# A change to a kernel

A Trainium2 kernel in Tile. Each change is traced through the code before it is run; then its result is given, and at the end why.

## The inputs

From the reference program:

~~~python
D_MODEL = 1024
BATCH = 1
SEQ = 128
DEPTH = 2
DEC_BATCH = 1
DEC_SEQ = 512
PAST_LEN = 128
GRID_W = 64
ATTN_BLOCK = 128
WINDOW = 128
SGU_CHUNK = 128
RET_CHUNK = 128
HEAD_DIM = 64
GROUP_WIDTH = D_MODEL // 4
A_HEADS = GROUP_WIDTH // HEAD_DIM
A_KV_HEADS = A_HEADS // 2
A_GROUP = A_HEADS // A_KV_HEADS
B_HEADS = 4
B_HEAD_DIM = GROUP_WIDTH // B_HEADS
C_HEADS = 4
C_HEAD_DIM = GROUP_WIDTH // C_HEADS
D_GROUPS = 4
D_GROUP_DIM = GROUP_WIDTH // D_GROUPS
POOL_WINDOWS = (2, 4, 8, 16)
D_FF = 2816
CONV_W = 3
ROPE_BASE = 10000.0
LN_EPS = 1e-5
NEG_INF = -1e30
SPLIT_SIZES = (GROUP_WIDTH, A_KV_HEADS * HEAD_DIM, A_KV_HEADS * HEAD_DIM,
               GROUP_WIDTH, GROUP_WIDTH,
               GROUP_WIDTH, GROUP_WIDTH, GROUP_WIDTH, GROUP_WIDTH, GROUP_WIDTH,
               GROUP_WIDTH)
IN_WIDTH = sum(SPLIT_SIZES)
kernel_name = "hybrid_prefix_diffusion_step"
F32 = jnp.float32
_first_inputs = setup_inputs
_narrow_inputs = setup_inputs
~~~

The reference program's inputs, by name, type and shape:

~~~text
x_prompt: float32 [1, 128, 1024]
x_sample: float32 [1, 512, 1024]
cache_attn_k: float32 [1, 2, 128, 2, 64]
cache_attn_v: float32 [1, 2, 128, 2, 64]
state_ret: float32 [1, 2, 2, 4, 64, 64]
c: float32 [1, 1024]
c_ctx: float32 [1024]
w_ada: float32 [2, 1024, 6144]
b_ada: float32 [2, 6144]
w_in: float32 [2, 1024, 2560]
w_out: float32 [2, 1024, 1024]
attn_sink: float32 [2, 4]
sgu_norm_w: float32 [2, 256]
sgu_norm_b: float32 [2, 256]
sgu_ws: float32 [2, 4, 128, 128]
sgu_bs: float32 [2, 4, 128]
ret_decay: float32 [2, 2, 4]
ret_gn_w: float32 [2, 2, 256]
pool_w: float32 [2, 4, 64, 64]
pool_scale: float32 [2, 256]
ffn_up: float32 [2, 1024, 5632]
ffn_conv_w: float32 [2, 3, 5632]
ffn_conv_b: float32 [2, 5632]
ffn_down: float32 [2, 2816, 1024]
ln_w: float32 [2, 2, 1024]
ln_b: float32 [2, 2, 1024]
~~~

## The kernel

This version passes the check below. Parts that the changes do not touch are left out, as marked.

~~~python
import math
from contextlib import ExitStack
import concourse.bass as bass
import concourse.tile as tile
from concourse import mybir
from concourse._compat import with_exitstack
F32 = mybir.dt.float32
F32R = mybir.dt.float32r
AF = mybir.ActivationFunctionType
ALU = mybir.AluOpType
AX = mybir.AxisListType
P = 128
D = 1024
KD = D // P
DEPTH = 2
NLAT = 512
DFF = 2816
KF = DFF // P
HD = 64
EPS = 1e-5
ALPHA = (2.0 * DEPTH) ** 0.25
SPLITS = (256, 128, 128, 256, 256, 256, 256, 256, 256, 256, 256)
OFFS = [sum(SPLITS[:i]) for i in range(len(SPLITS))]
O_QA, O_KA, O_VA, O_UB, O_VB, O_QC, O_KC, O_VC, O_GF, O_GB, O_PD = OFFS
POOL_WINDOWS = (2, 4, 8, 16)
W = 642
NT = 5
SPLIT_COL = 386
UW = 664
C_ID, C_BD, C_MASK, C_RELF, C_TRIF, C_RELB, C_TRIB = 0, 128, 256, 768, 896, 1024, 1152
C_IQ, C_KC, C_COS, C_SIN, C_PF = 1280, 1536, 1538, 2050, 2562
C_N = 2594
def tcol(t):
    return 0 if t == 0 else 130 + (t - 1) * P
def cond_of(t):
    return 0 if t == 0 else 1
def make_consts():
    import numpy as np
    f32 = np.float32
    c = np.zeros((P, C_N), f32)
    i = np.arange(P)
    c[:, C_ID:C_ID + P] = np.eye(P, dtype=f32)
    c[:, C_BD:C_BD + P] = np.where(i[:, None] // HD == i[None, :] // HD, f32(1.0 / HD), f32(0))
    c[:, C_MASK:C_MASK + P] = np.where(i[None, :] >= i[:, None], f32(0), f32(-1e30))
    c[:, C_MASK + 3 * P:C_MASK + 4 * P] = np.where(i[None, :] <= i[:, None], f32(0), f32(-1e30))
    rel = (i[None, :] - i[:, None]).astype(f32)
    c[:, C_RELF:C_RELF + P] = np.maximum(rel, 0)
    c[:, C_TRIF:C_TRIF + P] = np.where(rel >= 0, f32(0.125), f32(0))
    c[:, C_RELB:C_RELB + P] = np.maximum(-rel, 0)
    c[:, C_TRIB:C_TRIB + P] = np.where(rel <= 0, f32(0.125), f32(0))
    c[:, C_IQ:C_IQ + P] = (i + 1).astype(f32)[None, :]
    c[:, C_IQ + P:C_IQ + 2 * P] = (P - i).astype(f32)[None, :]
    c[:, C_KC] = (P - 1 - i).astype(f32)
    c[:, C_KC + 1] = i.astype(f32)
    half = HD // 2
    freqs = (f32(10000.0) ** (-np.arange(0, half, 2, dtype=f32) / f32(half))).astype(f32)
    t = np.arange(NLAT)
    for p in range(P):
        d = p % HD
        pos = (t // 64 if d < half else t % 64).astype(f32)
        ang = (pos * freqs[d % 16]).astype(f32)
        c[p, C_COS:C_COS + NLAT] = np.cos(ang).astype(f32)
        s = np.sin(ang).astype(f32)
        c[p, C_SIN:C_SIN + NLAT] = -s if (d % half) < 16 else s
    for g, win in enumerate(POOL_WINDOWS):
        n = P
        tt = np.arange(n)
        cnt = np.minimum(tt + win // 2, n) - np.maximum(tt - win // 2, 0)
        fac = (f32(win) / cnt.astype(f32)).astype(f32)
        rows = slice((g % 2) * HD, (g % 2) * HD + HD)
        b = C_PF + (g // 2) * 16
        c[rows, b:b + 8] = fac[:8][None, :]
        c[rows, b + 8:b + 16] = fac[-8:][None, :]
    return c
@with_exitstack
def kernel_body(
    ctx, tc, x_prompt, x_sample, cache_k, cache_v, state_ret, c_lat, c_ctx,
    w_ada, b_ada, w_in, w_out, attn_sink, sgu_nw, sgu_nb, sgu_ws, sgu_bs, ret_decay, ret_gn_w,
    pool_w, pool_scale, ffn_up, ffn_conv_w, ffn_conv_b, ffn_down, ln_w, ln_b, consts,
    y_prompt, y_sample, new_k, new_v, new_s,
):
    nc = tc.nc
    V, S, G, T = nc.vector, nc.scalar, nc.gpsimd, nc.tensor
    load, side = nc.sync.dma_start, nc.scalar.dma_start
    NW, NU = 12, 24
    one = ctx.enter_context(tc.tile_pool(name="one", bufs=1))
    par = ctx.enter_context(tc.tile_pool(name="par", bufs=2))
    stg = ctx.enter_context(tc.tile_pool(name="stg", bufs=2))
    wp = ctx.enter_context(tc.tile_pool(name="wp", bufs=NW))
    up = ctx.enter_context(tc.tile_pool(name="up", bufs=NU))
    sm = ctx.enter_context(tc.tile_pool(name="sm", bufs=8))
    pp = ctx.enter_context(tc.tile_pool(name="pp", bufs=8, space=bass.MemoryType.PSUM))
    drm = ctx.enter_context(tc.tile_pool(name="drm", bufs=2, space=bass.MemoryType.DRAM))
    cnt = [0]
    def nm(p):
        cnt[0] += 1
        return f"{p}{cnt[0]}"
    def unit(shape, name="u"):
        u = up.tile([P, UW], F32, tag="u", name=nm(name))[:, 0:math.prod(shape[1:])]
        if len(shape) == 3:
            u = u.rearrange("p (a b) -> p a b", b=shape[2])
        elif len(shape) == 4:
            u = u.rearrange("p (a b c) -> p a b c", b=shape[2], c=shape[3])
        return u
    def small(n, name="s"):
        return sm.tile([P, n], F32, tag=f"s{n}", name=nm(name))
    def bank(n=512, name="m"):
        return pp.tile([P, 512], F32, tag="m", name=nm(name))[:, 0:n]
    ident = one.tile([P, P], F32, name="ident")
    bd = one.tile([P, P], F32, name="bd")
    epsb = one.tile([P, 1], F32, name="epsb")
    mhalf = one.tile([P, 4], F32, name="mhalf")
    zero = one.tile([P, 2 * KD], F32, name="zero")
    hh = one.tile([P, KD, W], F32R, name="hh")
    hl = one.tile([P, KD, W], F32R, name="hl")
    y8 = one.tile([P, KD, W], F32, name="y8")
    cs = one.tile([P, KD, 2], F32, name="cs")
    scT = one.tile([P, KD, 32], F32, name="scT")
    hhf = hh.bitcast(F32)
    side(out=cs[:, :, 0], in_=c_ctx.rearrange("(p k) -> p k", k=KD))
    side(out=cs[:, :, 1], in_=c_lat[0].rearrange("(p k) -> p k", k=KD))
    side(out=ident, in_=consts[:, C_ID:C_ID + P])
    V.memset(scT, 0.0)
    V.memset(epsb, EPS)
    V.memset(mhalf, -0.5)
    V.memset(zero, 0.0)
    S.activation(out=scT[:, :, 0:2], in_=cs, func=AF.Silu)
    for h in (hh, hl):
        V.tensor_copy(out=h[:, :, 128:130], in_=zero.rearrange("p (k c) -> p k c", c=2))
    class Cols:
        n = 2
        def __init__(self, src, c0, regroup=False):
            self.src, self.c0, self.regroup = src, c0, regroup
        def dma(self):
            self.st = stg.tile([P, KD, 256], F32, tag="st", name=nm("st"))
            load(out=self.st, in_=self.src[:, self.c0:self.c0 + 256].rearrange("(k p) c -> p k c", p=P))
        def view(self, u):
            if self.regroup:
                v = self.st.rearrange("p k (kv g d) -> p k kv g d", kv=2, g=2)[:, :, :, u, :]
                return v, (KD, P), lambda w: w.rearrange("p k (kv d) -> p k kv d", kv=2)
            return self.st[:, :, u * P:(u + 1) * P], (KD, P), None
    class Vals(Cols):
        def view(self, u):
            return self.st[:, 4 * u:4 * u + 4, :], (4, 256), None
    class Rows:
        def __init__(self, chunks):
            self.chunks, self.n = chunks, len(chunks) // 2
        def dma(self):
            self.st = stg.tile([P, 4, 512], F32, tag="st", name=nm("st"))
            for j, pieces in enumerate(self.chunks):
                for p0, p1, ap in pieces:
                    load(out=self.st[p0:p1, j, :], in_=ap)
        def view(self, u):
            return self.st[:, 2 * u:2 * u + 2, :], (2, 512), None
    class AdaStage:
        n = 0
        def __init__(self, l, b, k):
            self.l, self.b, self.k = l, b, k
        def dma(self):
            self.st = stg.tile([P, 4, 512], F32, tag="st", name=nm("st"))
            wv = w_ada[self.l].rearrange("(p k) (j n) -> k p j n", k=KD, n=512)
            load(out=self.st, in_=wv[self.k][:, 4 * self.b:4 * self.b + 4, :])
    def split(view, shape, sub, eng):
        wh = wp.tile([P] + list(shape), F32R, tag="w", name=nm("wh"))
        wl = wp.tile([P] + list(shape), F32R, tag="w", name=nm("wl"))
        oh, of, ol = wh, wh.bitcast(F32), wl
        if sub is not None:
            oh, of, ol = sub(oh), sub(of), sub(ol)
        S.activation(out=oh, in_=view, func=AF.Copy)
        eng.tensor_tensor(out=ol, in0=view, in1=of, op=ALU.subtract)
        return wh, wl
    class Stream:
        NB = 2
        def __init__(self):
            self.stages, self.i_dma, self.i_split, self.u_split = [], 0, 0, 0
            self.ready, self.live, self.ada = [], 0, {}
            self.pool_share = 0
        def add(self, *st):
            self.stages += st
        def start(self):
            while self.i_dma < min(self.NB, len(self.stages)):
                self.stages[self.i_dma].dma()
                self.i_dma += 1
        def _done(self):
            if self.i_dma < len(self.stages):
                self.stages[self.i_dma].dma()
                self.i_dma += 1
        def advance(self, limit=99):
            while self.i_split < len(self.stages) and limit > 0:
                st = self.stages[self.i_split]
                if self.i_split >= self.i_dma:
                    break
                if isinstance(st, AdaStage):
                    ada_step(st)
                    self.i_split += 1
                    self._done()
                    limit -= 1
                    continue
                if self.live >= NW // 2:
                    break
                self.cnt = getattr(self, "cnt", 0) + 1
                eng = G if self.pool_share and self.cnt % self.pool_share == 0 else V
                self.ready.append(split(*st.view(self.u_split), eng))
                self.live += 1
                limit -= 1
                self.u_split += 1
                if self.u_split == st.n:
                    self.i_split += 1
                    self.u_split = 0
                    self._done()
        def take(self):
            if not self.ready:
                self.advance()
            return self.ready.pop(0)
        def free(self, n=1, limit=99):
            self.live -= n
            self.advance(limit)
    ws = Stream()
    class Ada:
        pass
    adas = {}
    def ada_new(l):
        a = Ada()
        a.modT = par.tile([P, 4, KD, 2], F32, tag="modT", name=nm("modT"))
        a.scratch = drm.tile([2, 2, D], F32, tag="gs", name=nm("gs"))
        adas[l] = a
    def ada_step(st):
        l, b, k = st.l, st.b, st.k
        if l not in adas:
            ada_new(l)
        a = adas[l]
        if k == 0:
            a.row = unit([P, 512], name="row")
            G.memset(a.row, 0.0)
            src = b_ada[l, 2048 * b:2048 * (b + 1)].rearrange("(j n) -> j n", n=512)
            for j in range(4):
                side(out=a.row[32 * j:32 * j + 2, :], in_=src[j].partition_broadcast(2))
            a.ps = bank(name="ada")
        for j in range(4):
            T.matmul(a.ps[32 * j:32 * j + 32, :], scT[:, k, :], st.st[:, j, :],
                     start=(k == 0), stop=(k == KD - 1), tile_position=(0, 32 * j))
        if k == KD - 1:
            V.tensor_tensor(out=a.row, in0=a.ps, in1=a.row, op=ALU.add)
            pending.append(lambda: ada_finish(a, b))
    pending = []
    def flush():
        while pending:
            pending.pop(0)()
    def ada_finish(a, b):
        for gate, j0 in {0: [], 1: [(0, 0)], 2: [(1, 2)]}[b]:
            for jj in range(2):
                j = j0 + jj
                side(out=a.scratch[gate, :, jj * 512:(jj + 1) * 512], in_=a.row[32 * j:32 * j + 2, :])
        pt = bank(name="adaT")
        ptv = pt.rearrange("p (q j c) -> p q j c", q=4, j=4)
        for q in range(4):
            T.transpose(pt[:, q * P:(q + 1) * P], a.row[:, q * P:(q + 1) * P], ident)
        for j0, s in {0: [(0, 0), (2, 1)], 1: [(2, 2)], 2: [(0, 3)]}[b]:
            for jj in range(2):
                V.tensor_copy(out=a.modT[:, s, 4 * jj:4 * jj + 4, :], in_=ptv[:, :, j0 + jj, 0:2])
    def gate_tiles(a, gate, h):
        out = []
        for cnd in range(2):
            g = unit([P, 512], name="gate")
            side(out=g, in_=a.scratch[gate, cnd, h * 512:(h + 1) * 512].partition_broadcast(P))
            out.append(g)
        return out
    def params(l):
        rows = unit([P, P], name="prow")
        side(out=rows[0:16, :], in_=ln_w[l].rearrange("a (m p) -> (a m) p", p=P))
        side(out=rows[16:32, :], in_=ln_b[l].rearrange("a (m p) -> (a m) p", p=P))
        side(out=rows[32:34, :], in_=pool_scale[l].rearrange("(m p) -> m p", p=P))
        side(out=rows[34:38, :], in_=ret_gn_w[l].rearrange("a (m p) -> (a m) p", p=P))
        cr = unit([P, 2, P], name="crow")
        side(out=cr[0:88, 0, :], in_=ffn_conv_w[l, 0:2].rearrange("t (f p) -> (t f) p", p=P))
        side(out=cr[0:44, 1, :], in_=ffn_conv_w[l, 2].rearrange("(f p) -> f p", p=P))
        side(out=cr[44:88, 1, :], in_=ffn_conv_b[l].rearrange("(f p) -> f p", p=P))
        pt = bank(name="prT")
        T.transpose(pt[:, 0:38], rows[0:38, :], ident[0:38, 0:38])
        T.transpose(pt[:, 128:216], cr[0:88, 0, :], ident[0:88, 0:88])
        T.transpose(pt[:, 256:344], cr[0:88, 1, :], ident[0:88, 0:88])
        prm = par.tile([P, 38], F32, tag="prm", name=nm("prm"))
        cwT = par.tile([P, 4, 44], F32, tag="cwT", name=nm("cwT"))
        V.tensor_copy(out=prm, in_=pt[:, 0:38])
        V.tensor_copy(out=cwT[:, 0:2, :], in_=pt[:, 128:216].rearrange("p (t f) -> p t f", t=2))
        V.tensor_copy(out=cwT[:, 2:4, :], in_=pt[:, 256:344].rearrange("p (t f) -> p t f", t=2))
        return prm, cwT
    def mods(a, prm_ln, which):
        sh, sc = a.modT[:, 2 * which], a.modT[:, 2 * which + 1]
        s = par.tile([P, KD, 2], F32, tag=f"ms{which}", name=nm("ms"))
        V.tensor_scalar(out=s, in0=sc, scalar1=1.0, scalar2=None, op0=ALU.add)
        if prm_ln is None:
            return s, sh
        w, bb = prm_ln
        bcol = par.tile([P, KD, 2], F32, tag=f"mb{which}", name=nm("mb"))
        V.tensor_tensor(out=bcol, in0=s, in1=bb.unsqueeze(2).to_broadcast([P, KD, 2]), op=ALU.mult)
        V.tensor_tensor(out=bcol, in0=bcol, in1=sh, op=ALU.add)
        V.tensor_tensor(out=s, in0=s, in1=w.unsqueeze(2).to_broadcast([P, KD, 2]), op=ALU.mult)
        return s, bcol
    def rstd_of(var, name="rs"):
        v = small(1, name + "v")
        V.tensor_scalar(out=v, in0=var, scalar1=EPS, scalar2=None, op0=ALU.add)
        r = small(1, name)
        G.tensor_tensor(out=r, in0=v, in1=mhalf[:, 0:1], op=ALU.pow)
        return r
    xs = {}
    res = {}
    stats = {}
    def load_res(src, h):
        for t in range(NT):
            x = unit([P, 512], name="xr")
            side(out=x, in_=src(t)[:, h * 512:(h + 1) * 512])
            xs[t, h] = x
    def resid(t, h, ps, gates, scaled):
        x = xs[t, h]
        tmp = unit([P, 512], name="rt")
        V.tensor_tensor(out=tmp, in0=ps, in1=gates[cond_of(t)], op=ALU.mult)
        if scaled:
            G.tensor_tensor(out=x, in0=x, in1=tmp, op=ALU.add)
        else:
            V.scalar_tensor_tensor(out=x, in0=x, scalar=ALPHA, in1=tmp, op0=ALU.mult, op1=ALU.add)
        if h == 0:
            stats[t] = sm.tile([P, 2, 6], F32, tag="bn", name=nm("bn"))
        V.bn_stats(out=stats[t][:, h, :], in_=x)
    def norm(t):
        mv = small(2, "mv")
        V.bn_aggr(out=mv, in_=stats[t])
        r = rstd_of(mv[:, 1:2])
        nb = small(1, "nb")
        V.scalar_tensor_tensor(out=nb, in0=mv[:, 0:1], scalar=-1.0, in1=r, op0=ALU.mult, op1=ALU.mult)
        S.activation(out=xs[t, 0], in_=xs[t, 0], func=AF.Identity, scale=r, bias=nb)
        V.tensor_scalar(out=xs[t, 1], in0=xs[t, 1], scalar1=mv[:, 0:1], scalar2=r,
                        op0=ALU.subtract, op1=ALU.mult)
    def ln_bcast(l, i, alpha):
        out = []
        for src in (ln_w, ln_b):
            hs = []
            for h in range(2):
                u = unit([P, 512], name="lnb")
                side(out=u, in_=src[l, i, h * 512:(h + 1) * 512].partition_broadcast(P))
                if alpha:
                    G.tensor_scalar(out=u, in0=u, scalar1=ALPHA, scalar2=None, op0=ALU.mult)
                hs.append(u)
            out.append(hs)
        return out
    def affine(t, lnwb, dst, engs):
        lw, lb = lnwb
        for h in range(2):
            x = xs.pop((t, h))
            engs[h].tensor_tensor(out=x, in0=x, in1=lw[h], op=ALU.mult)
            engs[h].tensor_tensor(out=x, in0=x, in1=lb[h], op=ALU.add)
            side(out=dst(t)[:, h * 512:(h + 1) * 512], in_=x)
    def to_h(t, sb):
        s, b = sb
        c = cond_of(t)
        c0 = tcol(t)
        pts = []
        for half in range(2):
            pt = bank(name="hT")
            for q in range(4):
                T.transpose(pt[:, q * P:(q + 1) * P], xs[t, half][:, q * P:(q + 1) * P], ident)
            pts.append(pt)
        for half in range(2):
# ... lines 364 to 368 left out
            ks = slice(4 * half, 4 * half + 4)
            S.activation(out=hh[:, ks, c0:c0 + P], in_=h32, func=AF.Copy)
            V.tensor_tensor(out=hl[:, ks, c0:c0 + P], in0=h32, in1=hhf[:, ks, c0:c0 + P], op=ALU.subtract)
    GA, GB = (0, SPLIT_COL), (SPLIT_COL, W)
    def fm_mm(u, lo, hi):
        wh, wl = u
        ps = bank(hi - lo, name="fm")
        for k in range(KD):
            T.matmul(ps, wh[:, k, :], hh[:, k, lo:hi], start=(k == 0), stop=False)
            T.matmul(ps, wl[:, k, :], hh[:, k, lo:hi], start=False, stop=False)
            T.matmul(ps, wh[:, k, :], hl[:, k, lo:hi], start=False, stop=(k == KD - 1))
        return ps
    class Mix:
        pass
    def attn_setup(m, l):
        m.mask = unit([P, 512], name="mask")
        side(out=m.mask, in_=consts[:, C_MASK:C_MASK + 512])
        m.cos = unit([P, 512], name="cos")
        side(out=m.cos, in_=consts[:, C_COS:C_COS + 512])
        m.sin = unit([P, 512], name="sin")
        side(out=m.sin, in_=consts[:, C_SIN:C_SIN + 512])
        m.sink = par.tile([P, 4], F32, tag="sink", name=nm("sink"))
        side(out=m.sink, in_=attn_sink[l].partition_broadcast(P))
        ckv = unit([P, 3, P], name="ckv")
        side(out=ckv[:, 0, :], in_=cache_k[0, l].rearrange("s k d -> s (k d)"))
        side(out=ckv[:, 1, :], in_=cache_v[0, l].rearrange("s k d -> s (k d)"))
        m.ck, m.cv, m.ckT = ckv[:, 0, :], ckv[:, 1, :], ckv[:, 2, :]
    def attn_setup2(m):
        pt = bank(P, name="ckT")
        T.transpose(pt, m.ck, ident)
        V.tensor_copy(out=m.ckT, in_=pt)
    def ret_setup(m, l):
        rt = unit([P, 512], name="reltri")
        side(out=rt, in_=consts[:, C_RELF:C_RELF + 512])
        iq = unit([P, 258], name="iq")
        side(out=iq, in_=consts[:, C_IQ:C_IQ + 258])
        dec = par.tile([P, 8], F32, tag="dec", name=nm("dec"))
        side(out=dec, in_=ret_decay[l].rearrange("a h -> (a h)").partition_broadcast(P))
        s0s = []
        for d in range(2):
            s0 = sm.tile([P, 2, HD], F32, tag="S", name=nm("S"), bufs=10)
# ... lines 410 to 412 left out
        ab = small(8, "ab")
        V.tensor_scalar(out=ab, in0=dec, scalar1=-1.0, scalar2=None, op0=ALU.mult)
        V.tensor_tensor(out=ab, in0=ab, in1=dec, op=ALU.min)
        tt = small(8, "tt")
        S.activation(out=tt, in_=ab, func=AF.Exp)
        yield
        q = small(8, "q")
        V.tensor_scalar(out=q, in0=tt, scalar1=2.0, scalar2=None, op0=ALU.add)
        V.reciprocal(out=q, in_=q)
        V.tensor_tensor(out=q, in0=q, in1=tt, op=ALU.mult)
        z = small(8, "z")
        V.tensor_tensor(out=z, in0=q, in1=q, op=ALU.mult)
        acc = small(8, "acc")
        V.tensor_scalar(out=acc, in0=z, scalar1=1.0 / 17, scalar2=1.0 / 15, op0=ALU.mult, op1=ALU.add)
        for n in (13, 11, 9, 7, 5, 3, 1):
            V.tensor_tensor(out=acc, in0=acc, in1=z, op=ALU.mult)
            V.tensor_scalar(out=acc, in0=acc, scalar1=1.0 / n, scalar2=None, op0=ALU.add)
        V.scalar_tensor_tensor(out=acc, in0=acc, scalar=2.0, in1=q, op0=ALU.mult, op1=ALU.mult)
        lgb = par.tile([P, 8], F32, tag="lgb", name=nm("lgb"))
        V.tensor_scalar(out=lgb, in0=dec, scalar1=0.0, scalar2=None, op0=ALU.min)
        V.tensor_tensor(out=lgb, in0=lgb, in1=acc, op=ALU.subtract)
        lgp = par.tile([P, 4], F32, tag="lgp", name=nm("lgp"))
        lv = lgb.rearrange("p (m a) -> p m a", a=2)
        V.tensor_copy(out=lgp[0:64, :], in_=lv[0:64, :, 0])
        V.tensor_copy(out=lgp[64:128, :], in_=lv[64:128, :, 1])
        m.st = [{}, {}]
        for d in range(2):
            s0 = s0s[d]
            sums = small(2, "ssum")
            V.tensor_reduce(out=sums, in_=s0, axis=AX.X, op=ALU.add)
            V.tensor_scalar(out=sums, in0=sums, scalar1=1.0 / HD, scalar2=None, op0=ALU.mult)
            V.tensor_tensor(out=s0, in0=s0, in1=sums.unsqueeze(2).to_broadcast([P, 2, HD]), op=ALU.subtract)
            m.st[d][1 if d == 0 else 4] = s0
        yield
        m.D = []
        for d in range(2):
            Dt = unit([P, 4, P], name="Dt")
            for h in range(4):
                S.activation(out=Dt[:, h, :], in_=rt[:, d * 256:d * 256 + P], func=AF.Exp,
                             scale=lgb[:, d * 4 + h:d * 4 + h + 1])
            G.tensor_tensor(out=Dt, in0=Dt,
                            in1=rt[:, d * 256 + P:d * 256 + 2 * P].unsqueeze(1).to_broadcast([P, 4, P]),
# ... lines 455 to 462 left out
        m.cd = par.tile([P, 4], F32, tag="cd", name=nm("cd"))
        S.activation(out=m.cd, in_=lgp, func=AF.Exp, scale=float(P))
        m.kd = par.tile([P, 8], F32, tag="kd", name=nm("kd"))
# ... lines 466 to 468 left out
        V.tensor_scalar(out=m.kd, in0=m.kd, scalar1=0.125, scalar2=None, op0=ALU.mult)
    def sgu_setup(m, l):
        w = unit([P, 4, P], name="ws")
        side(out=w, in_=sgu_ws[l].rearrange("h i j -> i h j"))
# ... lines 473 to 476 left out
        side(out=m.nwb[:, 0, :], in_=sgu_nw[l].partition_broadcast(P))
        side(out=m.nwb[:, 1, :], in_=sgu_nb[l].partition_broadcast(P))
# ... lines 479 to 483 left out
        S.activation(out=m.wsT, in_=pt.rearrange("p (h i) -> p h i", h=4), func=AF.Copy)
    def pool_setup(m, l):
        m.pw = par.tile([P, 2, HD], F32, tag="pw", name=nm("pw"))
        side(out=m.pw, in_=pool_w[l].rearrange("(t a) c d -> (a c) t d", a=2))
        m.pf = par.tile([P, 2, 2, 8], F32, tag="pf", name=nm("pf"))
        side(out=m.pf, in_=consts[:, C_PF:C_PF + 32].rearrange("p (t e c) -> p t e c", t=2, e=2))
    SWAP = [(i + 16) % 32 for i in range(32)]
    def rope(m, raw):
        sw = unit([P, NLAT], name="sw")
        V.stream_shuffle(out=sw, in_=raw[:, 130:W], mask=SWAP)
        V.tensor_tensor(out=sw, in0=sw, in1=m.sin, op=ALU.mult)
        G.tensor_tensor(out=raw[:, 130:W], in0=raw[:, 130:W], in1=m.cos, op=ALU.mult)
        V.tensor_tensor(out=raw[:, 130:W], in0=raw[:, 130:W], in1=sw, op=ALU.add)
# ... lines 497 to 504 left out
        side(out=new_v[0, l].rearrange("s k d -> s (k d)"), in_=m.v[:, 0, :])
# ... lines 506 to 508 left out
        S.activation(out=ko, in_=pt, func=AF.Copy)
        side(out=new_k[0, l].rearrange("s k d -> s (k d)"), in_=ko)
    def attn_block(m, t):
# ... lines 512 to 545 left out
        V.scalar_tensor_tensor(out=nm4, in0=mx, scalar=0.125, in1=m.sink, op0=ALU.mult, op1=ALU.max)
        es = small(4, "es")
        V.tensor_tensor(out=es, in0=m.sink, in1=nm4, op=ALU.subtract)
        V.tensor_scalar(out=nm4, in0=nm4, scalar1=-1.0, scalar2=None, op0=ALU.mult)
        yield
        S.activation(out=es, in_=es, func=AF.Exp)
# ... lines 552 to 555 left out
        V.tensor_tensor(out=sums, in0=sums, in1=es, op=ALU.add)
        V.reciprocal(out=sums, in_=sums)
# ... lines 558 to 560 left out
        for kv in range(2):
            yield
            for b0 in range(0, nb, 2):
# ... lines 564 to 569 left out
                PT = unit([P, len(bs_) * 256], name="PTs")
# ... lines 571 to 584 left out
        S.activation(out=y8[:, 0:2, c0:c0 + P], in_=po.rearrange("p (g q) -> p g q", g=2), func=AF.Copy)
    def tm_mm(t, units):
        ps = bank(256, name="tm")
        c0 = tcol(t)
        for k in range(KD):
            wh, wl = units[k // 4]
            T.matmul(ps, hh[:, k, c0:c0 + P], wh[:, k % 4, :], start=(k == 0), stop=False)
            T.matmul(ps, hh[:, k, c0:c0 + P], wl[:, k % 4, :], start=False, stop=False)
            T.matmul(ps, hl[:, k, c0:c0 + P], wh[:, k % 4, :], start=False, stop=(k == KD - 1))
        return ps
    def vb_out(m, t, ps):
        bn = sm.tile([P, 6], F32, tag="bn1", name=nm("bn1"))
        V.bn_stats(out=bn, in_=ps)
        mv = small(2, "mv")
        V.bn_aggr(out=mv, in_=bn)
# ... lines 600 to 603 left out
        V.tensor_scalar(out=v, in0=ps, scalar1=mv[:, 0:1], scalar2=r, op0=ALU.subtract, op1=ALU.mult)
        G.tensor_tensor(out=v, in0=v, in1=m.nwb[:, 0, :], op=ALU.mult)
        G.tensor_tensor(out=v, in0=v, in1=m.nwb[:, 1, :], op=ALU.add)
# ... lines 607 to 619 left out
        V.tensor_reduce(out=sums, in_=pv, axis=AX.X, op=ALU.add)
        V.tensor_scalar(out=sums, in0=sums, scalar1=1.0 / HD, scalar2=None, op0=ALU.mult)
        V.tensor_tensor(out=v.rearrange("p (h e) -> p h e", h=4), in0=pv,
                        in1=sums.unsqueeze(2).to_broadcast([P, 4, HD]), op=ALU.subtract)
# ... lines 624 to 637 left out
    def sgu_gate(p, ps, lo, hi):
        for a, b in ((lo, min(hi, P)), (max(lo, 130), hi)):
            if a < b:
                V.tensor_tensor(out=y8[:, 2 + p, a:b], in0=ps[:, a - lo:b - lo], in1=y8[:, 2 + p, a:b], op=ALU.mult)
    def ret_step(m, d, t, kv):
        s1 = sm.tile([P, 2, HD], F32, tag="S", name=nm("S"), bufs=10)
        for p in range(2):
            V.scalar_tensor_tensor(out=s1[:, p, :], in0=m.st[d][t][:, p, :],
                                   scalar=m.cd[:, d * 2 + p:d * 2 + p + 1],
                                   in1=kv[:, p, :], op0=ALU.mult, op1=ALU.add)
        return s1
    def ret_states(m, l):
        kvp = {}
        prev = None
        def products(t, kt, dirs):
# ... lines 653 to 671 left out
            elif t > 1:
                kk = sm.tile([P, 2, HD], F32, tag="S", name=nm("KV"), bufs=10)
# ... lines 674 to 731 left out
        S.activation(out=sq, in_=po, func=AF.Square)
        on = unit([P, 2, 2, P], name="on")
        S.activation(out=on, in_=po.rearrange("p (m d i) -> p m d i", m=2, d=2), func=AF.Copy)
# ... lines 735 to 738 left out
        S.activation(out=rs, in_=pv, func=AF.Sqrt, bias=epsb)
        V.reciprocal(out=rs, in_=rs)
        V.tensor_tensor(out=on, in0=on, in1=rs.rearrange("p (m d i) -> p m d i", m=2, d=2), op=ALU.mult)
# ... lines 742 to 746 left out
    def pool_in(ps_a, ps_b):
        x = unit([P, 664], name="px")
        for a, b in ((0, 8), (136, 144), (656, 664)):
            G.memset(x[:, a:b], 0.0)
        S.activation(out=x[:, 8:136], in_=ps_a[:, 0:P], func=AF.Copy)
        S.activation(out=x[:, 144:400], in_=ps_a[:, 130:386], func=AF.Copy)
        S.activation(out=x[:, 400:656], in_=ps_b, func=AF.Copy)
        return x
    def pool_mix(m, prm, pt, x):
        n = 664
        lo, hi = 1, n
        s = unit([P, n], name="p2")
        G.tensor_tensor(out=s[:, 1:n], in0=x[:, 0:n - 1], in1=x[:, 1:n], op=ALU.add)
# ... lines 760 to 791 left out
    def lane(*gens):
        lanes.append(list(gens))
    def tick():
        flush()
        for ln in list(lanes):
# ... lines 797 to 805 left out
            if not ln:
                lanes.remove(ln)
    def mixers(l, m, prm):
        attn_setup(m, l)
        pool_setup(m, l)
# ... lines 811 to 813 left out
        for i in range(4):
            us.append(ws.take())
            ps = fm_mm(us[i], *GA)
            S.activation(out=raws[i][:, 0:SPLIT_COL], in_=ps, func=AF.Copy)
            yield "start"
        attn_setup2(m)
        lane(ret_setup(m, l))
        for i in range(4):
            ps = fm_mm(us[i], *GB)
            S.activation(out=raws[i][:, SPLIT_COL:W], in_=ps, func=AF.Copy)
            if i < 3:
                rope(m, raws[i])
# ... lines 826 to 828 left out
        def keep(o):
            u = ws.take()
            ps = fm_mm(u, *GA)
            S.activation(out=o[:, 0:SPLIT_COL], in_=ps, func=AF.Copy)
            tick()
            ps = fm_mm(u, *GB)
            V.tensor_copy(out=o[:, SPLIT_COL:W], in_=ps)
            ws.free()
            tick()
            return o
        def vals(fn):
            u2 = [ws.take(), ws.take()]
            for t in range(NT):
                fn(m, t, tm_mm(t, u2))
                if t == NT - 1:
                    ws.free(2)
                tick()
        m.kc = [y8[:, 6, :], y8[:, 7, :]]
        u = ws.take()
        ps = fm_mm(u, *GA)
        S.activation(out=m.kc[0][:, 0:SPLIT_COL], in_=ps, func=AF.Copy)
        attn_values(m, raws[3], l)
        lane(attn_block(m, 1), attn_block(m, 3), attn_block(m, 0))
        tick()
        ps = fm_mm(u, *GB)
        V.tensor_copy(out=m.kc[0][:, SPLIT_COL:W], in_=ps)
        ws.free()
        tick()
        u = ws.take()
        ps = fm_mm(u, *GA)
        S.activation(out=m.kc[1][:, 0:SPLIT_COL], in_=ps, func=AF.Copy)
        tick()
        lane(attn_block(m, 2), attn_block(m, 4))
        ps = fm_mm(u, *GB)
        V.tensor_copy(out=m.kc[1][:, SPLIT_COL:W], in_=ps)
        ws.free()
        tick()
# ... lines 866 to 871 left out
        for d in range(2):
            for p in range(2):
                g = y8[:, 4 + p, :] if d == 0 else unit([P, W], name="g")
                u = ws.take()
                for lo, hi in (GA, GB):
                    ps = fm_mm(u, lo, hi)
                    S.activation(out=g[:, lo:hi], in_=ps, func=AF.Silu)
                    if hi == W:
                        G.tensor_scalar(out=g, in0=g, scalar1=prm[:, 34 + d * 2 + p:35 + d * 2 + p], scalar2=None,
                                        op0=ALU.mult)
                        ws.free()
# ... lines 883 to 886 left out
        for i in range(2):
# ... lines 888 to 893 left out
            if i == 0:
                lane(ret_out(m, 1), ret_out(m, 3))
            lane(pool_mix(m, prm, i, x))
            tick()
        vals(vb_out)
# ... lines 899 to 904 left out
        for p in range(2):
# ... lines 906 to 908 left out
            tick()
        while lanes:
            tick()
    def conv_a(cwT, f, ps):
        n = SPLIT_COL
        o = unit([P, W], name="cv")
        S.activation(out=o[:, 0:n], in_=ps, func=AF.Identity, scale=cwT[:, 1, f:f + 1], bias=cwT[:, 3, f:f + 1])
        V.scalar_tensor_tensor(out=o[:, 1:n], in0=ps[:, 0:n - 1], scalar=cwT[:, 0, f:f + 1], in1=o[:, 1:n],
                               op0=ALU.mult, op1=ALU.add)
        V.scalar_tensor_tensor(out=o[:, 0:n - 1], in0=ps[:, 1:n], scalar=cwT[:, 2, f:f + 1], in1=o[:, 0:n - 1],
                               op0=ALU.mult, op1=ALU.add)
        bnd = small(1, "bnd")
        V.tensor_scalar(out=bnd, in0=ps[:, n - 1:n], scalar1=cwT[:, 0, f:f + 1], scalar2=cwT[:, 3, f:f + 1],
                        op0=ALU.mult, op1=ALU.add)
        return o, bnd
    def conv_b(cwT, f, ps, o, bnd):
        n = W - SPLIT_COL
        ob = o[:, SPLIT_COL:W]
        S.activation(out=ob[:, 1:n], in_=ps[:, 1:n], func=AF.Identity, scale=cwT[:, 1, f:f + 1], bias=cwT[:, 3, f:f + 1])
        V.scalar_tensor_tensor(out=ob[:, 0:1], in0=ps[:, 0:1], scalar=cwT[:, 1, f:f + 1], in1=bnd,
                               op0=ALU.mult, op1=ALU.add)
        V.scalar_tensor_tensor(out=ob[:, 1:n], in0=ps[:, 0:n - 1], scalar=cwT[:, 0, f:f + 1], in1=ob[:, 1:n],
                               op0=ALU.mult, op1=ALU.add)
        V.scalar_tensor_tensor(out=o[:, SPLIT_COL - 1:W - 1], in0=ps, scalar=cwT[:, 2, f:f + 1],
                               in1=o[:, SPLIT_COL - 1:W - 1], op0=ALU.mult, op1=ALU.add)
    def wout_chunk(l, k, h):
        c = slice(h * 512, h * 512 + 512)
        if k >= 2:
            return [(0, P, w_out[l, k * P:(k + 1) * P, c])]
        return [(kv * HD, kv * HD + HD, w_out[l, kv * P + k * HD:kv * P + (k + 1) * HD, c]) for kv in range(2)]
    for k in range(KD):
        ws.add(AdaStage(0, 0, k))
    for l in range(DEPTH):
        win = w_in[l]
        fill = [AdaStage(0, b, k) for b in (1, 2) for k in range(KD)] if l == 0 else []
        for st in (Cols(win, O_QA, True), Cols(win, O_KA), Cols(win, O_KC), Vals(win, O_VC), Cols(win, O_QC),
                   Cols(win, O_GF), Cols(win, O_GB), Cols(win, O_PD), Vals(win, O_VB), Cols(win, O_UB)):
            ws.add(st)
            if st.src is win and st.c0 != O_QA:
                ws.add(*fill[:2])
                fill = fill[2:]
        for h in range(2):
            for k0 in (0, 4):
                ws.add(Rows([wout_chunk(l, k, h) for k in range(k0, k0 + 4)]))
        fill = [AdaStage(l + 1, b, k) for b in range(3) for k in range(KD)] if l + 1 < DEPTH else []
        for fp in range(KF // 2):
            ws.add(Cols(ffn_up[l], fp * 256), *fill[:1])
            ws.add(Cols(ffn_up[l], DFF + fp * 256), *fill[1:2 if fp else 3])
            fill = fill[2 if fp else 3:]
        ws.add(*fill)
        for h in range(2):
            for k0 in range(0, KF, 4):
                ws.add(Rows([[(0, P, ffn_down[l, k * P:(k + 1) * P, h * 512:h * 512 + 512])]
                             for k in range(k0, min(k0 + 4, KF))]))
    def x_in(t):
        return x_prompt[0] if t == 0 else x_sample[0, (t - 1) * P:t * P, :]
    def y_out(t):
        return y_prompt[0] if t == 0 else y_sample[0, (t - 1) * P:t * P, :]
    ws.start()
    load_res(x_in, 0)
    load_res(x_in, 1)
    prm, cwT = params(0)
    for t in range(NT):
        ws.advance(1)
        for h in range(2):
            pt = bank(name="xT")
            for q in range(4):
                T.transpose(pt[:, q * P:(q + 1) * P], xs[t, h][:, q * P:(q + 1) * P], ident)
            dst = y8[:, 4 * h:4 * h + 4, tcol(t):tcol(t) + P]
            if h == 0:
                V.tensor_copy(out=dst, in_=pt.rearrange("p (q c) -> p q c", q=4))
            else:
                S.activation(out=dst, in_=pt.rearrange("p (q c) -> p q c", q=4), func=AF.Copy)
    ws.advance(KD - NT)
    flush()
    sb = mods(adas[0], None, 0)
    for k in range(KD):
        for c, a, b in ((0, 0, P), (1, 130, W)):
            V.tensor_scalar(out=y8[:, k, a:b], in0=y8[:, k, a:b], scalar1=sb[0][:, k, c:c + 1],
                            scalar2=sb[1][:, k, c:c + 1], op0=ALU.mult, op1=ALU.add)
            S.activation(out=hh[:, k, a:b], in_=y8[:, k, a:b], func=AF.Copy)
            V.tensor_tensor(out=hl[:, k, a:b], in0=y8[:, k, a:b], in1=hhf[:, k, a:b], op=ALU.subtract)
    ws.advance()
    side(out=bd, in_=consts[:, C_BD:C_BD + P])
    late = []
    for l in range(DEPTH):
        m = Mix()
        step = 0
        for _ in mixers(l, m, prm):
            if late and step < 1:
                late.pop(0)()
            step += 1
        sf = mods(adas[l], (prm[:, 0:8], prm[:, 16:24]), 1)
        xd = drm.tile([NT, P, D], F32, tag="xd", name=nm("xd"))
        src = x_in if l == 0 else (lambda t, x=xd_prev: x[t])
        gates = gate_tiles(adas[l], 0, 0)
        load_res(src, 0)
        for h in range(2):
            if h == 1:
                gates = gate_tiles(adas[l], 0, 1)
                load_res(src, 1)
                lnb = ln_bcast(l, 0, True)
            us = [ws.take() for _ in range(4)]
            for i, t in enumerate(range(NT)):
                c0 = tcol(t)
                if h == 0:
                    for tt in ([0, 1] if t == 0 else [t + 1] if t + 1 < NT else []):
                        c1 = tcol(tt)
                        S.activation(out=hh[:, :, c1:c1 + P], in_=y8[:, :, c1:c1 + P], func=AF.Copy)
                        V.tensor_tensor(out=hl[:, :, c1:c1 + P], in0=y8[:, :, c1:c1 + P], in1=hhf[:, :, c1:c1 + P],
                                        op=ALU.subtract)
                ps = bank(name="wo")
                for k in range(KD):
                    wh, wl = us[k // 2]
                    T.matmul(ps, hh[:, k, c0:c0 + P], wh[:, k % 2, :], start=(k == 0), stop=False)
                    T.matmul(ps, hh[:, k, c0:c0 + P], wl[:, k % 2, :], start=False, stop=False)
                    T.matmul(ps, hl[:, k, c0:c0 + P], wh[:, k % 2, :], start=False, stop=(k == KD - 1))
                    if t == NT - 1 and k % 2 == 1:
                        ws.free()
                if h == 1 and t > 0:
                    to_h(t - 1, sf)
                    affine(t - 1, lnb, lambda t_: xd[t_], (G, G))
                resid(t, h, ps, gates, l > 0)
                if h == 1:
                    norm(t)
        late.append(lambda: (to_h(NT - 1, sf), affine(NT - 1, lnb, lambda t_: xd[t_], (G, G))))
        LAG = 2
        act, outs, queue = [], {}, []
# ... lines 1037 to 1040 left out
        def finish_b(item):
            (br, f), u, o, bnd = item
            ps = fm_mm(u, *GB)
            conv_b(cwT, br * KF + f, ps, o, bnd)
            outs[br, f] = o
            if br == 1:
                a, g = outs.pop((0, f)), outs.pop((1, f))
                S.activation(out=a, in_=a, func=AF.Silu)
                dst = y8[:, f - KF + KD, :] if f >= KF - KD else unit([P, W], name="act")
                G.tensor_tensor(out=dst, in0=a, in1=g, op=ALU.mult)
                act.append(dst)
            ws.free()
            flush()
        for i, (br, f) in enumerate(order):
            u = ws.take()
            ps = fm_mm(u, *GA)
            if i == 0:
                late.pop(0)()
            o, bnd = conv_a(cwT, br * KF + f, ps)
            queue.append(((br, f), u, o, bnd))
            if len(queue) > LAG:
                finish_b(queue.pop(0))
        while queue:
            finish_b(queue.pop(0))
        nxt = l + 1 < DEPTH
        gates = gate_tiles(adas[l], 1, 0)
        load_res(lambda t: xd[t], 0)
        if nxt:
            prm2, cwT2 = params(l + 1)
            sb = mods(adas[l + 1], (prm[:, 8:16], prm[:, 24:32]), 0)
        xd_prev = drm.tile([NT, P, D], F32, tag="xd", name=nm("xd"))
        def act_split(k, a, b):
            S.activation(out=hh[:, k % KD, a:b], in_=act[k][:, a:b], func=AF.Copy)
            V.tensor_tensor(out=hl[:, k % KD, a:b], in0=act[k][:, a:b], in1=hhf[:, k % KD, a:b], op=ALU.subtract)
        TAIL = 8
        steps = [(h, k) for h in range(2) for k in range(KF)]
        def prep(i):
            if i < len(steps):
                k = steps[i][1]
                act_split(k, 0, P)
                act_split(k, 130, W)
        AHEAD = 2
# ... lines 1083 to 1086 left out
        def dmm(ps, t, k):
            c0 = tcol(t)
            wh, wl = us[k // 2]
            s_ = k % KD
            T.matmul(ps, hh[:, s_, c0:c0 + P], wh[:, k % 2, :], start=(k == 0), stop=False)
            T.matmul(ps, hh[:, s_, c0:c0 + P], wl[:, k % 2, :], start=False, stop=False)
            T.matmul(ps, hl[:, s_, c0:c0 + P], wh[:, k % 2, :], start=False, stop=(k == KF - 1))
        for h in range(2):
            pss = [bank(name="dn") for _ in range(NT)]
            us = {}
            cut = KF if h == 0 else KF - TAIL
            for k in range(KF):
                if k % 2 == 0:
                    us[k // 2] = ws.take()
                if k >= cut:
                    continue
                for t in range(NT):
                    dmm(pss[t], t, k)
                if k % 2 == 1:
                    ws.free()
                if done < len(steps):
                    prep(done)
                    done += 1
                if h == 1 and k == 9:
                    gates = gate_tiles(adas[l], 1, 1)
                    load_res(lambda t, x=xd: x[t], 1)
                if h == 1 and k == 11:
                    lnb = ln_bcast(l, 1, nxt)
            while h == 1 and done < len(steps):
                prep(done)
                done += 1
            if h == 0:
                for t in range(NT):
                    resid(t, 0, pss[t], gates, True)
                continue
            for t in range(NT):
                for k in range(cut, KF):
                    dmm(pss[t], t, k)
                    if t == NT - 1 and k % 2 == 1:
                        ws.free()
                if nxt and t > 0:
                    to_h(t - 1, sb)
                    affine(t - 1, lnb, lambda t_, x=xd_prev: x[t_], (G, G))
                resid(t, 1, pss[t], gates, True)
                norm(t)
                if not nxt:
                    affine(t, lnb, y_out, (G, V))
        if nxt:
            late.append(lambda x=xd_prev: (to_h(NT - 1, sb), affine(NT - 1, lnb, lambda t_: x[t_], (G, G))))
            prm, cwT = prm2, cwT2
_INS = ['x_prompt', 'x_sample', 'cache_attn_k', 'cache_attn_v', 'state_ret', 'c', 'c_ctx',
        'w_ada', 'b_ada', 'w_in', 'w_out', 'attn_sink', 'sgu_norm_w', 'sgu_norm_b', 'sgu_ws', 'sgu_bs',
        'ret_decay', 'ret_gn_w', 'pool_w', 'pool_scale', 'ffn_up', 'ffn_conv_w', 'ffn_conv_b', 'ffn_down',
        'ln_w', 'ln_b']
_OUTS = [(1, P, D), (1, NLAT, D), (1, DEPTH, P, 2, HD), (1, DEPTH, P, 2, HD), (1, DEPTH, 2, 4, HD, HD)]
def kernel(**inputs):
# ... lines 1143 to 1150 left out
    for name, a in feeds:
        a = _np.ascontiguousarray(a)
        arrays[f"in_{name}_dram"] = a
        args.append(nc.dram_tensor(f"in_{name}_dram", a.shape, _mybir.dt.from_np(a.dtype), kind="ExternalInput").ap())
    for i, shape in enumerate(_OUTS):
        args.append(nc.dram_tensor(f"out_{i}_dram", shape, F32, kind="ExternalOutput").ap())
# ... lines 1157 to 1161 left out
~~~

## The check

Each version is built for the chip and then run in the instruction-level simulator with its race detector on. The run must end, and the outputs must be finite and agree with the reference within bounds. A version can fail by a data race, a semaphore race, a deadlock, NaN or inf, wrong values, a read of memory that it has not written, or a refusal by the build. The simulator fills memory that was never written with NaN and refuses most reads of bytes that still belong to an earlier tile. Tile gives a tile its slot at its first write; tiles of one tag take their slots in the order in which the code first writes them, while other ready work may be reordered; a deadlock over slots is found when the kernel is built. The race detector takes semaphore waits and drains, with what follows from them, as order. Queue order serves between TensorE's matmuls and transposes, except in the row-tile case below; on another engine it does not order a compute instruction's write after an earlier compute instruction's read, whatever the distance. It also counts as data races, when nothing orders them, two engines on one PSUM bank and 32-partition quadrant, reads included; two matmuls from different row tiles of one tiling mode into one bank and quadrant; and two Pool instructions in which different Q7 cores both read or both write the same 16 partitions, the cores being counted from each operand's start partition. A wait on an engine's compute instruction covers its earlier compute instructions. Most reads of SBUF or PSUM bytes last written under another tensor's name are refused, padding included.

## Change 1, to the kernel above

~~~diff
--- before.py
+++ after.py
@@ -82,10 +82,10 @@
     nc = tc.nc
     V, S, G, T = nc.vector, nc.scalar, nc.gpsimd, nc.tensor
     load, side = nc.sync.dma_start, nc.scalar.dma_start
-    NW, NU = 12, 24
+    NW, NU = 12, 23
     one = ctx.enter_context(tc.tile_pool(name="one", bufs=1))
     par = ctx.enter_context(tc.tile_pool(name="par", bufs=2))
-    stg = ctx.enter_context(tc.tile_pool(name="stg", bufs=2))
+    stg = ctx.enter_context(tc.tile_pool(name="stg", bufs=3))
     wp = ctx.enter_context(tc.tile_pool(name="wp", bufs=NW))
     up = ctx.enter_context(tc.tile_pool(name="up", bufs=NU))
     sm = ctx.enter_context(tc.tile_pool(name="sm", bufs=8))
@@ -117,14 +117,10 @@
     cs = one.tile([P, KD, 2], F32, name="cs")
     scT = one.tile([P, KD, 32], F32, name="scT")
     hhf = hh.bitcast(F32)
-    side(out=cs[:, :, 0], in_=c_ctx.rearrange("(p k) -> p k", k=KD))
-    side(out=cs[:, :, 1], in_=c_lat[0].rearrange("(p k) -> p k", k=KD))
-    side(out=ident, in_=consts[:, C_ID:C_ID + P])
     V.memset(scT, 0.0)
     V.memset(epsb, EPS)
     V.memset(mhalf, -0.5)
     V.memset(zero, 0.0)
-    S.activation(out=scT[:, :, 0:2], in_=cs, func=AF.Silu)
     for h in (hh, hl):
         V.tensor_copy(out=h[:, :, 128:130], in_=zero.rearrange("p (k c) -> p k c", c=2))
     class Cols:
@@ -170,36 +166,38 @@
         eng.tensor_tensor(out=ol, in0=view, in1=of, op=ALU.subtract)
         return wh, wl
     class Stream:
-        NB = 2
+        NB = 3
         def __init__(self):
             self.stages, self.i_dma, self.i_split, self.u_split = [], 0, 0, 0
-            self.ready, self.live, self.ada = [], 0, {}
-            self.pool_share = 0
+            self.ready, self.live = [], 0
+            self.pool_share = self.clock = self.count = 0
         def add(self, *st):
             self.stages += st
         def start(self):
             while self.i_dma < min(self.NB, len(self.stages)):
-                self.stages[self.i_dma].dma()
+                self._dma()
+        def _dma(self):
+            if self.i_dma < len(self.stages):
+                st = self.stages[self.i_dma]
+                st.dma()
+                st.born = self.clock
                 self.i_dma += 1
-        def _done(self):
-            if self.i_dma < len(self.stages):
-                self.stages[self.i_dma].dma()
-                self.i_dma += 1
-        def advance(self, limit=99):
-            while self.i_split < len(self.stages) and limit > 0:
+        def advance(self, limit=99, age=2):
+            self.clock += 1
+            while self.i_split < self.i_dma and limit > 0:
                 st = self.stages[self.i_split]
-                if self.i_split >= self.i_dma:
-                    break
                 if isinstance(st, AdaStage):
+                    if self.clock - st.born < age:
+                        break
                     ada_step(st)
                     self.i_split += 1
-                    self._done()
+                    self._dma()
                     limit -= 1
                     continue
                 if self.live >= NW // 2:
                     break
-                self.cnt = getattr(self, "cnt", 0) + 1
-                eng = G if self.pool_share and self.cnt % self.pool_share == 0 else V
+                self.count += 1
+                eng = G if self.pool_share and self.count % self.pool_share == 0 else V
                 self.ready.append(split(*st.view(self.u_split), eng))
                 self.live += 1
                 limit -= 1
@@ -207,10 +205,10 @@
                 if self.u_split == st.n:
                     self.i_split += 1
                     self.u_split = 0
-                    self._done()
+                    self._dma()
         def take(self):
-            if not self.ready:
-                self.advance()
+            while not self.ready:
+                self.advance(1, 0)
             return self.ready.pop(0)
         def free(self, n=1, limit=99):
             self.live -= n
@@ -306,8 +304,8 @@
     xs = {}
     res = {}
     stats = {}
-    def load_res(src, h):
-        for t in range(NT):
+    def load_res(src, h, only=None):
+        for t in range(NT) if only is None else (only,):
             x = unit([P, 512], name="xr")
             side(out=x, in_=src(t)[:, h * 512:(h + 1) * 512])
             xs[t, h] = x
@@ -965,11 +963,15 @@
     def y_out(t):
         return y_prompt[0] if t == 0 else y_sample[0, (t - 1) * P:t * P, :]
     ws.start()
-    load_res(x_in, 0)
-    load_res(x_in, 1)
-    prm, cwT = params(0)
+    side(out=cs[:, :, 0], in_=c_ctx.rearrange("(p k) -> p k", k=KD))
+    side(out=cs[:, :, 1], in_=c_lat[0].rearrange("(p k) -> p k", k=KD))
+    side(out=ident, in_=consts[:, C_ID:C_ID + P])
     for t in range(NT):
-        ws.advance(1)
+        load_res(x_in, 0, t)
+        load_res(x_in, 1, t)
+    S.activation(out=scT[:, :, 0:2], in_=cs, func=AF.Silu)
+    for t in range(NT):
+        ws.advance(1, 0)
         for h in range(2):
             pt = bank(name="xT")
             for q in range(4):
@@ -979,15 +981,28 @@
                 V.tensor_copy(out=dst, in_=pt.rearrange("p (q c) -> p q c", q=4))
             else:
                 S.activation(out=dst, in_=pt.rearrange("p (q c) -> p q c", q=4), func=AF.Copy)
-    ws.advance(KD - NT)
+    prm, cwT = params(0)
+    ws.advance(KD - NT, 0)
     flush()
     sb = mods(adas[0], None, 0)
-    for k in range(KD):
-        for c, a, b in ((0, 0, P), (1, 130, W)):
-            V.tensor_scalar(out=y8[:, k, a:b], in0=y8[:, k, a:b], scalar1=sb[0][:, k, c:c + 1],
-                            scalar2=sb[1][:, k, c:c + 1], op0=ALU.mult, op1=ALU.add)
-            S.activation(out=hh[:, k, a:b], in_=y8[:, k, a:b], func=AF.Copy)
-            V.tensor_tensor(out=hl[:, k, a:b], in0=y8[:, k, a:b], in1=hhf[:, k, a:b], op=ALU.subtract)
+    prev = None
+    for i, (segs, k) in enumerate([(g, k) for g in (((0, 0, P), (1, 130, SPLIT_COL)), ((1, SPLIT_COL, W),))
+                                   for k in range(KD)] + [(None, None)]):
+        if segs is not None:
+            for c, a, b in segs:
+                sc_, sh_ = sb[0][:, k, c:c + 1], sb[1][:, k, c:c + 1]
+                S.activation(out=hh[:, k, a:b], in_=y8[:, k, a:b], func=AF.Identity, scale=sc_, bias=sh_)
+                V.tensor_scalar(out=y8[:, k, a:b], in0=y8[:, k, a:b], scalar1=sc_, scalar2=sh_,
+                                op0=ALU.mult, op1=ALU.add)
+        if prev is not None:
+            for c, a, b in prev[0]:
+                V.tensor_tensor(out=hl[:, prev[1], a:b], in0=y8[:, prev[1], a:b], in1=hhf[:, prev[1], a:b],
+                                op=ALU.subtract)
+        prev = (segs, k)
+        if i in (3, 7):
+            ws.pool_share = 1
+            ws.advance(1)
+            ws.pool_share = 0
     ws.advance()
     side(out=bd, in_=consts[:, C_BD:C_BD + P])
     late = []
~~~

### Trace

1. The diff, hunk by hunk.
- `NW, NU = 12, 23`: the unit tag "u" loses one slot. `stg` goes from 2 to 3 slots of tag "st".
- The `cs` and `ident` DMAs and the Silu into `scT` leave the setup.
- `Stream`: `NB = 3`, a `clock`, `born` per stage, an `age` test for `AdaStage`, `_dma` for `_done`, and a looping `take`.
- `load_res` gains `only`.
- Startup: the moved DMAs and Silu, loads per t, `advance(1, 0)`, `params(0)` after the transposes.
- First modulation: two column groups, `hh` straight from ACT, `hl` one step later, and two splits with `pool_share = 1`.

2. Space. `one`: 512 + 512 + 32 + 32 + 64 + 3 × 20544 + 64 + 1024 = 63872 bytes. `stg`: 3 × 8192 = 24576. `wp`: 12 × 4096 = 49152. `up`: 23 × 2656 = 61088. These give 198688. Printed `sm` tags: four small tags at 256, `bn` 512, `bn1` 256, `S` 10 × 512, in all 6912. Printed `par` tags: 512 + 320 + 1408 + 512 + 6 × 64 + 1024 + 256 = 4416. The total is 210016. The Trainium skill's SBUF page gives about 208 KiB, so about 2,800 bytes remain for tiles in left-out lines (in `sgu_setup`, for instance). The full total cannot be formed. Net growth is 8192 − 2656 = 5536. No refusal follows from printed lines, but the margin is thin.

3. Do the moved writes still precede their readers? `V.memset(scT, 0.0)` stays in the setup. The `cs` DMAs come after `ws.start()`, then Silu writes `scT[:, :, 0:2]`, and only then does `ws.advance(1, 0)` reach `T.matmul(... scT[:, k, :] ...)`. `ident` is loaded before the first transpose. `ws.start()` only issues loads into `st`. `epsb`, `zero` and the gap columns 128:130 of `hh` and `hl` are still written in the setup. The question closes on code order, with Tile supplying the waits.

4. Startup trips. `start` loads stages 0, 1, 2 with `born` 0. Five calls `advance(1, 0)` run ada k = 0..4 at clocks 1..5, each followed by `_dma` of stages 3..7. `advance(3, 0)` at clock 6 runs k = 5, 6, 7 and loads stages 8 (QA), 9 (KA), 10 (ada b=1, k=0). At k = 7 the add into `a.row` is queued and `pending` filled; `flush()` then writes `modT` slots 0 and 1 before `mods(adas[0], None, 0)`. Nothing unwritten is read. Units: ten `xr`, one `row`, then `prow` and `crow`: 13 of 23.

5. Three stage slots. `_dma` for stage i+3 is called only after `i_split` has passed stage i, so all readers of its slot are already written in the code. The initial three fill the three slots and stage 3 takes the slot of stage 0. No slot cycle arises.

6. Can `take` spin for ever? `while not self.ready: self.advance(1, 0)` makes progress unless `live >= 6` with nothing ready, or the stream has ended. With age 0 an `AdaStage` is never held back. The largest printed holdings are four units: the `us` of the mixers, of the output projection, and of the down tail (k = 14..21 takes four). Four is under six. An exhausted stream would already have broken `ready.pop(0)` in the kernel before.

7. Can the age test leave `modT` unwritten at a read? Stages are consumed strictly in order. For layer 0 the 16 fill stages sit after KA, KC, VC, QC, GF, GB, PD and VB, two each, so taking any UB unit forces all of them; `tick` then flushes, before `sf = mods(adas[0], ..., 1)`. For layer 1, b=0 is spread over the first FFN stages and later takes force it; `flush()` in `finish_b` follows. Of 24 stages, 3 + 10 × 2 = 23 are placed and one trails before the down rows. Is it delayed past the last flush? It was loaded when the stage three before it ended, several clocks earlier, and the last `finish_b` calls each do `ws.free()` and then `flush()`. The test `clock - born < 2` is false by then. Even a delay would only keep one row alive until the next layer's `tick`, since b=2 feeds only later uses.

8. Do 23 unit slots suffice? Down phase of layer 0: 14 activation units (f < 14; the other 8 live in `y8`), 2 gates, 5 `xr`, `prow` and `crow`: 23. Should a row still live, `crow` would wait for `prow`, which its own transpose releases without needing `crow`; no cycle. By the h = 0 `resid` the parameter units are gone: 21 plus an `rt` is 22 at most. At h = 1: 5 + 2 + 5 + 4 = 16 plus the few activations still to be split. Output projection, h = 1: 16 plus `rt` and a row. FFN: 14 activations, about five conv outputs and a row, with `order` left out. In the mixers the units of `attn_block`, `ret_setup`, `pool_mix` and others are partly left out, so their peak cannot be counted. This remains an open risk, not a finding.

9. The modulation loop. i = 0: ACT reads old `y8[:, 0, a:b]` into `hh` with `scale=sc_, bias=sh_`, then V rewrites `y8` in place. If V came first, the result would be modulated twice; the ACT read is written first and Tile tracks the WAR dependency. i = 1 does k = 1 and then forms `hl` for k = 0. i = 8 starts columns 386:642 and finishes k = 7 of the first group. i = 16 has `segs` None and finishes k = 7 of the second. The columns 0:128, 130:386, 386:642 cover the old ranges. ACT's fused multiply-add may round differently from V, but `hl = y8 − hhf` uses the real `hh`, so the sum still restores `y8`. Scale and bias are [P, 1] slices, legal pointer operands on both engines.

10. Splits at i = 3 and 7. Clocks 7 and 8; the stage is QA, `count % 1 == 0`, so `G` subtracts. All operands are in SBUF and start at partition 0, so every Q7 core keeps its own 16 partitions and no PSUM is involved. The grouped view has strides k 256, kv 128, d 1, within a 3-D free pattern. `wl` is an F32R output on Pool; `split` already provides that engine choice, yet no printed line proves it was exercised, and the Trainium skill does not say that Pool refuses it. `live` reaches 2, and `pool_share` returns to 0.

11. The following `ws.advance()` at clock 9: KA gives two units (`live` 4); stage 10 has 9 − 6 = 3 and runs; stage 11, born at 8, has 1 and stops the loop. Four units are ready, and the mixers' first loop takes exactly four. The next free advances past stage 11. The b=1 matmuls open one PSUM bank beside the `fm` banks, out of 8.

12. Weighing. The riskiest new access is the in-place V rewrite of `y8` after the ACT read, closed by their written order and tracked WAR. Startup writes, stage slots and stream progress close too. What stays open is the unit peak in the mixers (deadlock) and about 3 KB of space for unseen tiles. No failure follows from the printed lines; the forecast is a pass.

Verdict before the run: it passes the check (chance of passing: 77 in 100).

### Result

The version passed the check.

## Why change 1 passed

A near version deadlocked:

~~~text
DeadlockException: Deadlock detected!
Tile st905_6531 (needed by I-6532, InstDMACopy from kernel.py::152) is waiting for a slot of tag 'st' of pool 'stg' (bufs=2); all of that tag's slots are held by st873_6319, st880_6394.
Tile prow888_6413 (needed by I-6414, InstDMACopy from kernel.py::270) is waiting for a slot of tag 'u' of pool 'up' (bufs=21); all of that tag's slots are held by act578_3561, act585_3628, act608_3839, act615_3906, act641_4134, act648_4201, act671_4412, act678_4479, act701_4690, act708_4757, act731_4968, act738_5035, act764_5263, act771_5330, gate881_6399, gate882_6401, xr883_6403, xr884_6405, xr885_6407, xr886_6409, xr887_6411.
[cut]
~~~

From that version to this one (the hunks that bear on the fault; 6 others are left out):

~~~diff
--- before.py
+++ after.py
@@ -83,8 +83,8 @@
     V, S, G, T = nc.vector, nc.scalar, nc.gpsimd, nc.tensor
     load, side = nc.sync.dma_start, nc.scalar.dma_start
-    NW, NU = 12, 21
+    NW, NU = 12, 23
     one = ctx.enter_context(tc.tile_pool(name="one", bufs=1))
     par = ctx.enter_context(tc.tile_pool(name="par", bufs=2))
-    stg = ctx.enter_context(tc.tile_pool(name="stg", bufs=2))
+    stg = ctx.enter_context(tc.tile_pool(name="stg", bufs=3))
     wp = ctx.enter_context(tc.tile_pool(name="wp", bufs=NW))
     up = ctx.enter_context(tc.tile_pool(name="up", bufs=NU))
~~~

The easiest place to break is layer 0's entry to the down projection. Fourteen `act` units are alive (22 less the 8 in `y8`), and `steps` runs over `h in range(2)`, so each is read again for h = 1. Then come two `gate` and five `xr` units: 21. After them `params(l + 1)` writes `prow` and `crow`.

The gates and `xr` are read by `resid`, whose `rt` unit is first written after `prow` in the same tag; the acts go only with the h = 1 `prep`, which rewrites `hh` slots that the h = 0 down matmuls must read first, and those write `dn` banks that come after `prT` of `params` in their tag. So `prow` needs a 22nd slot.

The near version had `NW, NU = 12, 21`. Its message lists exactly 14 acts, 2 gates and 5 `xr` as holders, with `prow888_6413` waiting. `NW, NU = 12, 23` gives both parameter units a slot. The rule is that tiles of one tag are first written in code order, and the message shows the waiting tile and the holders of all 21 slots.

The `st` wait is likely a consequence: `prT` needs `prow`, so no down matmul can run to free a `w` slot for the next weight split. Neither 22 units, nor 23 with `bufs=2` for `stg`, is shown (not run). The build failed, so nothing would reach a chip.

The trace in hindsight. The forecast was right. Step 8 decided it: its count of 14 activations, 2 gates, 5 `xr`, `prow` and `crow` is 23, and the near version's holder list confirms the first 21. Step 8 left the mixers' unit peak open because `attn_block`, `ret_setup` and others are partly left out, and step 2 left about 2,800 bytes for unseen tiles; the pass settles that both fit in the build. Step 10's doubt about a Pool subtract into F32R is settled only for the build and the simulator.

To carry over. When a tag's slot count is cut to buy space elsewhere, count the tiles live at each phase change, keeping those that a later pass reads again, and add the tiles written before the first of them can be released.
